# Gated block with convolutions, windowed attention and latent attention

A Trainium2 kernel in raw Bass, and a series of changes to it. Each change is traced through the code, then its result is given.

The kernel runs `L` layers over `S` sequences, one block of engine programs per pass, and normalises the rows, projects them, runs four gated branches into `cat`, and projects `cat` back. PE does the matmuls and transposes, the scalar engine the exponentials and the high parts of the split operands, the vector engine the low parts, maxima and gating, and Pool the inverse square roots in `brs`, `rsq` and `ors`. In the windowed attention, unit `u` uses slot `u % 2` of `Pd`, `PTd` and `tmpD`, and its output goes through PSUM bank `6 + u % 2`. Counting semaphores in `q` order the engines: a producer increments on completion, and a consumer waits for the count that its unit number gives.

## The inputs

The reference program's inputs, by name, type and shape:

~~~text
x_prompt: float32 [1, 1024, 1024]
x_sample: float32 [1, 1024, 1024]
g_pre: float32 [2, 1024]
g_post: float32 [2, 1024]
w_in: float32 [2, 1024, 3168]
w_out: float32 [2, 1024, 1024]
conv_a_w: float32 [2, 3, 256]
conv_a_b: float32 [2, 256]
mla_g_q: float32 [2, 192]
mla_w_q_up: float32 [2, 192, 384]
mla_g_kv: float32 [2, 128]
mla_w_kv_up: float32 [2, 128, 512]
conf_w_dw: float32 [2, 31, 256]
conf_b_dw: float32 [2, 256]
conf_ln_g: float32 [2, 256]
conf_ln_b: float32 [2, 256]
conf_w_pw: float32 [2, 256, 256]
swa_sink: float32 [2, 4]
rel_bias: float32 [32, 4]
~~~

## The kernel

This version passes the check below. Parts that the changes do not touch are left out, as marked.

~~~python
import math
from contextlib import ExitStack
import numpy as np
import concourse.bass as bass
from concourse import mybir
F32 = mybir.dt.float32
F32R = mybir.dt.float32r
ACT = mybir.ActivationFunctionType
ALU = mybir.AluOpType
AX = mybir.AxisListType
P = 128
D = 1024
T = 1024
L = 2
S = 2
KD = D // P
NT = T // P
HALF = 512
GW = D // 4
HD = 64
HEADS = GW // HD
NOPE, ROPE = 64, 32
QR, KVR = 3 * D // 16, D // 8
TAPS_A, TAPS_C = 3, 31
PAD_C = (TAPS_C - 1) // 2
BUCKETS, WINDOW, MAX_DIST = 32, 128, 128
EPS = 1e-6
NEG = -1e30
EARLY = 4
B_SCALE = (NOPE + ROPE) ** -0.5
D_SCALE = HD ** -0.5
CHUNKS = ["dq0", "dq1", "dk", "dv", "dg0", "dg1",
# ... lines 33 to 35 left out
C = {name: n for n, name in enumerate(CHUNKS)}
NC = len(CHUNKS)
LATER = ["pw0", "pw1", "bcast_kv", "dv_t", "bv0", "bv1", "rope", "rope_sw",
# ... lines 39 to 41 left out
RAW = CHUNKS[:16] + ["w_pw"] + CHUNKS[16:] + ["w_q", "w_kv"] + [f"w_out{k}" for k in range(KD)]
POS = {name: n for n, name in enumerate(RAW)}
RAWS = 3
STATS = 3
XS = 4
XP = 2
TH = ["dg0", "dg1", "cvb0", "cvb1", "cg0", "cg1", "ag0", "ag1", "bg0", "cz0", "cz1", "bg1"]
TH = {name: n + 1 for n, name in enumerate(TH)}
CAT = {"ag0": 0, "ag1": 1, "bg0": 2, "bg1": 3, "cg0": 4, "cg1": 5, "dg0": 6, "dg1": 7}
P_AW, P_AB = 0, 2 * TAPS_A
P_CW = P_AB + 2
P_CB = P_CW + 2 * TAPS_C
P_LG, P_LB = P_CB + 2, P_CB + 4
P_GQ, P_GKV = P_CB + 6, P_CB + 8
P_SINK = P_GKV + 1
P_N = P_SINK + HEADS
NB = HEADS * NT
W_OUT_AT = {NB * 5 // 8 + 2 * k: k for k in range(EARLY)}
class Chain:
    def __init__(self, eng, sem):
        self.eng, self.sem, self.n = eng, sem, 0
    def add(self, ins):
        self.n += 1
        ins.then_inc(self.sem, 1)
        return self.n
    def wait(self, n=None):
        n = self.n if n is None else n
        if n > 0:
            self.eng.wait_ge(self.sem, n)
def build(nc, x, w_in, w_out, w_q, w_kv, w_pw, par, g_pre, g_post, rel_bias, onehot, band, rope, y):
    with ExitStack() as ctx:
        base = nc.sbuf_base
        top = [(base + 63) // 64 * 64]
        def region(kb):
            at = top[0]
            top[0] += int(kb * 1024)
            assert top[0] <= nc.sbuf_usable_end, (top[0], nc.sbuf_usable_end)
            return at
        def at(name, shape, dt, addr):
            return nc.alloc_sbuf_tensor_at(name, shape, dt, offset=addr)
        def sem(name):
            return ctx.enter_context(nc.semaphore(name))
# ... lines 84 to 98 left out
        K = 1024
# ... lines 100 to 127 left out
        UP = T + 2 * PAD_C + 2
# ... lines 129 to 142 left out
        small = [r_small]
        def sm(name, cols, dt=F32, rows=P):
            t = at(name, [rows, cols], dt, small[0])
            small[0] += (4 * cols + 31) // 32 * 32
            assert small[0] <= top[0]
            return t
# ... lines 149 to 156 left out
        crs = sm("crs", NT)
        bvar = sm("bvar", 3 * NT)
        brs = sm("brs", 2 * NT)
        rsq = sm("rsq", NT)
        ngs = sm("ngs", HEADS)
        oss = sm("oss", NT)
        ors = sm("ors", NT)
        dmx = sm("dmx", 4)
        dnm = sm("dnm", 4)
        des = sm("des", 4)
        dsm = sm("dsm", 4)
        dex = sm("dex", 4)
        drc = sm("drc", 4 * NT)
        bmx = sm("bmx", NB)
        bnb = sm("bnb", NB)
        bsm = sm("bsm", NB)
        brc = sm("brc", NB)
        tmpD = at("tmpD", [P, 2, P], F32, r_pw)
        rbD = at("rbD", [P, 2, P], F32, r_pw + K)
        tmpB = at("tmpB", [P, 2, 256], F32, r_pw)
        rbB = at("rbB", [P, 2, 256], F32, r_pw + 2 * K)
        junk = at("junk", [P, D], F32, r_b + 8 * K)
        oh = at("oh", [BUCKETS, 512], F32, r_cat)
        rb = at("rb", [BUCKETS, HEADS], F32, r_cat + 2 * K)
        bandT = at("bandT", [HEADS, 512], F32, r_cat + 4 * K)
        bvec = at("bvec", [HEADS, 512], F32, r_cat + 6 * K)
        ps = ctx.enter_context(nc.psum_tensor("ps", [P, 8, 512], F32))
        vec_dram = nc.dram_tensor("bias_by_distance", (HEADS, P, 512), F32, kind="Internal")
        p_ld, p_st, p_rd, p_id, p_mm, p_bv = (sem(n) for n in ("p_ld", "p_st", "p_rd", "p_id", "p_mm", "p_bv"))
        with nc.Block() as block:
            @block.gpsimd
            def _(pool):
                pool.memset(ident[:, :], 0.0).then_inc(p_id, 1)
                pool.memset(ones[:, :], 1.0)
                pool.memset(expo[:, :], -0.5)
                pool.wait_ge(p_id, 1)
                pool.affine_select(out=ident[:, :], in_=ident[:, :], compare_op=ALU.not_equal, fill=1.0,
                                   base=0, pattern=[[-1, P]], channel_multiplier=1).then_inc(p_id, 1)
            @block.sync
            def _(sp):
# ... lines 197 to 200 left out
                sp.wait_ge(p_bv, 1)
                sp.dma_start(vec_dram.ap(), bvec[:, :].unsqueeze(1).broadcast_to([HEADS, P, 512])).then_inc(p_st, 16)
                sp.wait_ge(p_st, 16)
                sp.dma_start(bias[:, :, :], bass.AP(vec_dram, P - 1, [[511, P], [512 * P, HEADS], [1, 384]])
                             ).then_inc(p_rd, 16)
                for n in range(XP):
                    sp.dma_start(xp[:, n, :], x[0, n * P:(n + 1) * P, :]).then_inc(p_rd, 16)
                sp.dma_start(gpre[:, :], g_pre[0:1].broadcast_to([P, D])).then_inc(p_rd, 16)
                for i in range(RAWS):
                    sp.dma_start(raw[:, i, :], w_in[0, i]).then_inc(p_rd, 16)
                sp.dma_start(parT[:, :], par[0]).then_inc(p_rd, 16)
                sp.wait_ge(p_rd, 16 * (2 + XP + 1 + RAWS + 1))
            @block.tensor
            def _(pe):
                pe.wait_ge(p_ld, 48)
                pe.matmul(ps[0:HEADS, 0, :], rb[:, :], oh[:, :], start=True, stop=True).then_inc(p_mm, 1)
            @block.vector
            def _(dve):
                dve.wait_ge(p_mm, 1)
                dve.tensor_tensor(bvec[:, :], ps[0:HEADS, 0, :], bandT[:, :], ALU.add).then_inc(p_bv, 1)
        names = ("next_ld gpost_ld sq_ok rs_ok xn_ok xt_ok hhi hlo whi wlo ch_done th_ok th_used "
                 "pads_ok own_dve own_act own_pool conv_own conv_ok st_cp mcol_ok xc_ok xsq_ok cvar_ok crs_ok y_ok "
                 "chi_ok clo_ok st_b bsq_ok bstat_ok brs_ok dst_hi dst_lo vd_hi vd_lo lat_hi lat_lo kr_ok "
                 "ke_hi ke_lo ko_ok zero_ok ds_mm ds_ok dm_ok de_ok dr_ok dt_mm dpt_hi dpt_lo do_mm do_tmp do_ok "
                 "rbc_ok vb_hi vb_lo qr_ok qr_hi qr_lo kt_ok k_hi k_lo q_hi q_lo qrope_ok "
                 "bs_mm bm_ok be_ok br_ok bt_mm bpt_hi bpt_lo bo_mm bo_tmp bo_ok "
                 "chi2 clo2 o_mm osq_ok ovar_ok ors_ok o1_ok o2_ok "
                 "free0 free1").split()
        q = {n: sem(n) for n in names}
        x_ld = [sem(f"x_ld{i}") for i in range(XS)]
        y_st = [sem(f"y_st{i}") for i in range(XS)]
        w_ld = [sem(f"w_ld{i}") for i in range(RAWS)]
        per_pass = list(q.values()) + x_ld + y_st + w_ld
        read_by = {"dv_t": ("vd_lo", 1), "bv0": ("vb_lo", NT // 2), "bv1": ("vb_lo", NT)}
        for p in range(2):
            read_by |= {f"bk{p}": ("kt_ok", p + 1), f"bqn{p}": ("q_lo", 2 * p + 2),
# ... lines 237 to 244 left out
        def x_tile(n):
            return xp[:, n, :] if n < XP else xs[:, (n - XP) % XS, :]
        def x_landed(n):
            return x_ld[(n - XP) % XS], 16 * ((n - XP) // XS + 1)
        def residual_landed(n):
            before = len([m for m in range(XP, NT) if (m - XP) % XS == n % XS])
            return x_ld[n % XS], 16 * (before + n // XS + 1)
        def free_at(name):
            s_, value = read_by[name]
            return q[s_], value
        def pair(c):
            return ps[:, 2 * (c % 2):2 * (c % 2) + 2, :].rearrange("p b n -> p (b n)")
        def chunk_ps(name):
            return pair(C[name])
        def keys(n):
            k0, k1 = max(0, n - 1), min(NT - 1, n + 1)
            return k0, k1 - k0 + 1, (k0 - n + 1) * P
        DU = [(n, kv) for n in range(NT) for kv in range(2)]
        CONV_STEPS = {C["cg0"] + i: t for i, t in enumerate(
            np.array_split(np.arange(TAPS_C), C["bq0"] - C["cg0"]))}
        with nc.Fori(0, L) as layer:
          with nc.Fori(0, S) as seq:
            with nc.Block() as block:
                @block.sync
                def _(sp):
                    lay = bass.ds(layer, 1)
                    sq_ = bass.ds(seq, 1)
                    def load_g(src, s_):
                        sp.dma_start(gvec[:, :], src[lay].broadcast_to([P, D])).then_inc(s_, 16)
                    def load_x(src, n, slot):
                        sp.dma_start(xs[:, slot, :], src[sq_, n * P:(n + 1) * P, :]
                                     .rearrange("o p d -> (o p) d")).then_inc(x_ld[slot], 16)
                    def load_norm(src):
                        for n in range(XP, NT):
                            if n >= XP + XS:
                                sp.wait_ge(q["xt_ok"], n - XS + 1)
                            load_x(src, n, (n - XP) % XS)
                    def prefetch(src, seq_, lay_):
                        for n in range(XP):
                            sp.dma_start(xp[:, n, :], src[seq_, n * P:(n + 1) * P, :].rearrange("o p d -> (o p) d")
                                         ).then_inc(q["next_ld"], 16)
                        sp.dma_start(gpre[:, :], g_pre[lay_].broadcast_to([P, D])).then_inc(q["next_ld"], 16)
                        for i in range(RAWS):
                            sp.dma_start(raw[:, i, :], w_in[lay_, i].rearrange("o p n -> (o p) n")
                                         ).then_inc(q["next_ld"], 16)
                        sp.dma_start(parT[:, :], par[lay_].rearrange("o p c -> (o p) c")).then_inc(q["next_ld"], 16)
# ... lines 291 to 314 left out
                    def residual(src):
                        for n in range(NT):
                            if n < XS:
                                sp.wait_ge(q["bs_mm"], NB)
                            else:
                                sp.wait_ge(y_st[n % XS], 16)
                            load_x(src, n, n % XS)
                            if n >= 1:
                                store(n - 1)
                    def store(n):
                        sp.wait_ge(q["o2_ok"], n + 1)
                        sp.dma_start(y[sq_, n * P:(n + 1) * P, :].rearrange("o p d -> (o p) d"),
                                     xs[:, n % XS, :]).then_inc(y_st[n % XS], 16)
# ... lines 328 to 344 left out
                def _(pe):
                    mm, tr = pe.matmul, pe.transpose
                    three = ((0, 0), (0, 1), (1, 0))
                    def x_transpose(n):
                        pe.wait_ge(q["xn_ok"], n + 1)
                        if n >= 2:
                            pe.wait_ge(q["hlo"], n - 1)
                        b = 4 + 2 * (n % 2)
                        for k in range(KD):
                            last = tr(ps[:, b + k // 4, k % 4 * P:(k % 4 + 1) * P],
                                      x_tile(n)[:, k * P:(k + 1) * P], ident[:, :])
                        last.then_inc(q["xt_ok"], 1)
                    def wait_pair(c):
                        if c >= 2:
                            pe.wait_ge(*free_at(by_number[c - 2]))
# ... lines 360 to 372 left out
                    def column_sums(bank, col, parts):
                        for n in range(NT):
                            for j, t in enumerate(parts):
                                last = mm(ps[:, bank, col + n:col + n + 1], t[:, n * P:(n + 1) * P],
                                          ones[0:t.shape[0], 0:1], start=(j == 0), stop=(j == len(parts) - 1))
                        return last
                    def spread(dst, src):
                        for n in range(NT):
                            last = tr(dst[:, n * P:(n + 1) * P], src[:, n:n + 1].broadcast_to([P, P]),
                                      ident[:, :])
                        return last
# ... lines 384 to 415 left out
                    for m in range(2):
# ... lines 417 to 426 left out
                        last.then_inc(q["ch_done"], 1)
                    pe.wait_ge(q["brs_ok"], 1)
                    wait_pair(C["bcast_kv"])
                    spread(chunk_ps("bcast_kv"), brs[:, NT:2 * NT]).then_inc(q["ch_done"], 1)
# ... lines 431 to 435 left out
                    def d_scores(u):
                        n, kv = DU[u]
                        k0, nk, _ = keys(n)
                        if u >= 2:
                            pe.wait_ge(q["ds_ok"], u - 1)
                        else:
                            pe.wait_ge(*free_at(("dv_t", "bcast_kv")[u]))
                        for g in range(2):
                            for part in range(2):
                                last = mm(ps[:, 2 * (u % 2) + g, 0:nk * P],
                                          Qst[:, 2 * kv + g, n * P:(n + 1) * P],
                                          Kst[:, kv, part, k0 * P:(k0 + nk) * P],
                                          start=(part == 0), stop=(part == 1))
                        last.then_inc(q["ds_mm"], 1)
                    def d_transpose(u):
                        n, kv = DU[u]
                        _, nk, _ = keys(n)
                        pe.wait_ge(q["de_ok"], u + 1)
                        if u >= 1:
                            pe.wait_ge(q["dpt_lo"], u)
                        else:
                            pe.wait_ge(q["y_ok"], 2)
                        for b in range(nk):
                            for g in range(2):
                                last = tr(bank45[:, (2 * b + g) * P:(2 * b + g + 1) * P],
                                          Pd[:, u % 2, g, b * P:(b + 1) * P], ident[:, :])
                        last.then_inc(q["dt_mm"], 1)
                    def d_out(u):
                        n, kv = DU[u]
                        k0, nk, _ = keys(n)
                        if u >= 2:
                            pe.wait_ge(q["do_ok"], u - 1)
                        pe.wait_ge(q["dr_ok"], u + 1)
                        for g in range(2):
                            tr(ps[:, 6 + u % 2, (2 + g) * P:(3 + g) * P],
                               drc[:, 2 * u + g:2 * u + g + 1].broadcast_to([P, P]), ident[:, :])
                        pe.wait_ge(q["dpt_lo"], u + 1)
                        for b in range(nk):
                            for part in range(2):
                                last = mm(ps[:, 6 + u % 2, 0:2 * P], Vd[:, k0 + b, kv, :, :],
                                          PTd[:, u % 2, part, b * 2 * P:(b + 1) * 2 * P],
                                          start=(b == 0 and part == 0), stop=(b == nk - 1 and part == 1))
                        last.then_inc(q["do_mm"], 1)
                    pe.wait_ge(q["dst_lo"], 8)
                    pe.wait_ge(q["vd_lo"], 1)
                    pe.wait_ge(q["bstat_ok"], 3)
                    NU = len(DU)
                    for i in range(NU + 2):
                        if i < NU:
# ... lines 485 to 490 left out
                    for c, t0 in (("bv0", 0), ("bv1", NT // 2)):
                        pe.wait_ge(q["ds_ok"], NU)
                        wait_pair(C[c])
                        for i in range(NT // 2):
# ... lines 495 to 525 left out
                    def b_scores(u):
                        h, i = divmod(u, NT)
                        if i == 0:
                            pe.wait_ge(q["k_lo"], h + 1)
                            pe.wait_ge(q["q_lo"], h + 1)
                            pe.wait_ge(q["qrope_ok"], h + 1)
                            pe.wait_ge(q["ko_ok"], 1)
                            pe.wait_ge(q["zero_ok"], 2)
                        if u % (2 * NT) < 2:
                            p = u // (2 * NT)
# ... lines 536 to 545 left out
                    def b_transpose(u):
                        pe.wait_ge(q["be_ok"], u + 1)
                        for half in range(2):
                            if u >= 1:
                                pe.wait_ge(q["bpt_lo"], 2 * u + half - 1)
                            else:
                                pe.wait_ge(q["dpt_lo"], NU)
                            for k in range(NT // 2):
                                col = half * HALF + k * P
                                last = tr(ps[:, 4 + half, k * P:(k + 1) * P], Pb[:, u % 2, col:col + P], ident[:, :])
                            last.then_inc(q["bt_mm"], 1)
                    def b_out(w, half):
                        h = 2 * w // NT
                        bank = ps[:, 6 + w % 2, :]
                        if half == 0:
                            if w >= 2:
                                pe.wait_ge(q["bo_ok"], w - 1)
                            else:
                                pe.wait_ge(q["do_ok"], NU)
                            pe.wait_ge(q["br_ok"], 2 * w + 2)
                            for i in range(2):
# ... lines 567 to 601 left out
                def _(pool):
                    own = Chain(pool, q["own_pool"])
                    def rsqrt(dst, src, signal):
                        pool.tensor_tensor(dst, src, expo[:, 0:src.shape[1]], ALU.pow).then_inc(signal, 1)
                    for n in range(NT):
                        pool.wait_ge(q["sq_ok"], n + 1)
                        own.add(pool.tensor_scalar(ss[:, n:n + 1], ss[:, n:n + 1], 1.0 / D, EPS, ALU.mult, ALU.add))
                        own.wait()
                        rsqrt(rs[:, n:n + 1], ss[:, n:n + 1], q["rs_ok"])
                    pool.wait_ge(q["cvar_ok"], 1)
                    rsqrt(crs[:, :], cvar[:, :], q["crs_ok"])
                    pool.wait_ge(q["bstat_ok"], 3)
                    own.add(pool.tensor_tensor(brs[:, 0:NT], bvar[:, 0:NT], expo[:, :], ALU.pow))
                    rsqrt(brs[:, NT:2 * NT], bvar[:, 2 * NT:3 * NT], q["brs_ok"])
                    own.wait()
                    pool.tensor_scalar(rsq[:, :], brs[:, 0:NT], B_SCALE, None, ALU.mult).then_inc(q["brs_ok"], 1)
                    for n in range(NT):
                        pool.wait_ge(q["ovar_ok"], n + 1)
                        rsqrt(ors[:, n:n + 1], oss[:, n:n + 1], q["ors_ok"])
                @block.scalar
                def _(act):
                    own = Chain(act, q["own_act"])
                    bank45 = ps[:, 4:6, :].rearrange("p b n -> p (b n)")
                    def square_x(n):
                        if n >= XP:
                            act.wait_ge(*x_landed(n))
                        if n >= 1:
                            act.wait_ge(q["sq_ok"], n)
                        act.activation(junk[:, :], x_tile(n), ACT.Square,
                                       accum_out=ss[:, n:n + 1]).then_inc(q["sq_ok"], 1)
                    def h_hi(n):
                        act.wait_ge(q["xt_ok"], n + 1)
                        b = 4 + 2 * (n % 2)
                        act.activation(hT[:, 0, :, n * P:(n + 1) * P],
                                       ps[:, b:b + 2, :].rearrange("p b (k t) -> p (b k) t", t=P),
                                       ACT.Copy).then_inc(q["hhi"], 1)
                    def split_hi(name):
                        i = POS[name]
# ... lines 640 to 653 left out
                        else:
# ... lines 655 to 657 left out
                            dst = woR[int(name[5:])][:, 0, :]
                        act.activation(dst, src, ACT.Copy).then_inc(q["whi"], 1)
                    def tanh_half(name, src):
                        n = TH[name]
                        if n > 1:
                            act.wait_ge(q["th_used"], n - 1)
                        return act.activation(th[:, :], src, ACT.Tanh, scale=0.5).then_inc(q["th_ok"], 1)
                    def evacuate(name):
# ... lines 666 to 680 left out
                        else:
                            if name == "bq0":
                                act.wait_ge(*free_at("ag1"))
                            dst = rawB[:, C[name] - C["bq0"], :]
                        act.activation(dst, chunk_ps(name), ACT.Copy).then_inc(free_at(name)[0], 1)
                    def b_square(j):
                        rows = (P, QR - P, P)[j]
                        act.wait_ge(*free_at(("bq0", "bq1", "bkv")[j]))
                        if j:
                            act.wait_ge(q["st_b"], j)
                        act.activation(aC[0:rows, :], rawB[0:rows, j, :], ACT.Square).then_inc(q["bsq_ok"], 1)
# ... lines 692 to 700 left out
                    for c, name in enumerate(CHUNKS):
# ... lines 702 to 714 left out
                        if name == "bg0":
# ... lines 716 to 718 left out
                            for j in range(2):
                                act.wait_ge(q["th_used"], TH[f"cz{j}"])
                                if j == 0:
                                    act.wait_ge(q["st_cp"], 3)
                                act.activation(cHi[:, j, :], accC[:, j, :], ACT.Copy).then_inc(q["chi_ok"], 1)
                    act.wait_ge(q["ch_done"], NC)
                    for j, rows, dst in ((0, P, qlR[:, 0, 0, :]), (1, QR - P, qlR[0:QR - P, 1, 0, :]), (2, P, kvR[:, 0, :])):
                        act.activation(dst, rawB[0:rows, j, :], ACT.Copy,
                                       scale=parT[0:rows, P_GQ + j:P_GQ + j + 1]).then_inc(q["lat_hi"], 1)
                    for h in range(HEADS):
                        r = HD * (h % 2)
                        act.activation(Qst[r:r + HD, h, :], rawD[r:r + HD, h // 2, :], ACT.Copy).then_inc(q["dst_hi"], 1)
                    for kv in range(2):
                        r = HD * kv
                        for r2 in range(0, P, HD):
                            act.activation(Kst[r2:r2 + HD, kv, 0, :], rawD[r:r + HD, 2, :], ACT.Copy).then_inc(q["dst_hi"], 1)
                    act.wait_ge(q["ch_done"], C["bcast_kv"] + 1)
                    act.activation(rbc[:, :], chunk_ps("bcast_kv"), ACT.Copy).then_inc(free_at("bcast_kv")[0], 1)
                    act.wait_ge(q["ch_done"], C["dv_t"] + 1)
                    act.activation(Vd[:, :, :, 0, :], chunk_ps("dv_t").rearrange("p (t v d) -> p t v d", t=NT, v=2),
                                   ACT.Copy).then_inc(q["vd_hi"], 1)
                    act.wait_ge(q["kr_ok"], 1)
                    act.wait_ge(q["dst_lo"], 8)
                    act.activation(Ke[HD:HD + ROPE, 0, :], rawB[HD:HD + ROPE, 1, :], ACT.Copy).then_inc(q["ke_hi"], 1)
                    act.wait_ge(q["ke_lo"], 1)
                    act.activation(Ko[ROPE:2 * ROPE, :, :], Ke[HD:HD + ROPE, :, :].bitcast(F32), ACT.Copy).then_inc(q["ko_ok"], 1)
                    act.wait_ge(q["lat_lo"], 3)
                    split_hi("w_q")
                    split_hi("w_kv")
                    def d_exp(u):
                        n, kv = DU[u]
                        _, nk, _ = keys(n)
                        s2 = 2 * (u % 2)
                        act.wait_ge(q["dm_ok"], u + 1)
                        for g in range(2):
                            act.activation(Pd[:, u % 2, g, 0:nk * P], Pd[:, u % 2, g, 0:nk * P], ACT.Exp,
                                           bias=dnm[:, s2 + g:s2 + g + 1], accum_out=dsm[:, s2 + g:s2 + g + 1])
                        act.activation(dex[:, s2:s2 + 2], des[:, s2:s2 + 2], ACT.Exp).then_inc(q["de_ok"], 1)
                    def d_hi(u):
                        n, kv = DU[u]
                        _, nk, _ = keys(n)
                        act.wait_ge(q["dt_mm"], u + 1)
                        if u >= 2:
                            act.wait_ge(q["do_mm"], u - 1)
                        act.activation(PTd[:, u % 2, 0, 0:nk * 2 * P], bank45[:, 0:nk * 2 * P], ACT.Copy).then_inc(q["dpt_hi"], 1)
                    def d_half(u):
                        act.wait_ge(q["do_mm"], u + 1)
                        if u == 0:
                            act.wait_ge(q["ch_done"], C["pw1"] + 1)
                        if u >= 2:
                            act.wait_ge(q["do_ok"], u - 1)
                        b = ps[:, 6 + u % 2, :]
                        act.activation(tmpD[0:HD, u % 2, :], b[HD:P, 0:P], ACT.Copy)
                        act.activation(tmpD[HD:P, u % 2, :], b[0:HD, P:2 * P], ACT.Copy)
                        act.activation(rbD[0:HD, u % 2, :], b[0:HD, 2 * P:3 * P], ACT.Copy)
                        act.activation(rbD[HD:P, u % 2, :], b[HD:P, 3 * P:4 * P], ACT.Copy).then_inc(q["do_tmp"], 1)
                    NU = len(DU)
                    for i in range(NU + 3):
                        if 1 <= i <= NU:
                            d_hi(i - 1)
                        if i < NU:
                            d_exp(i)
                        if 2 <= i <= NU + 1:
                            d_half(i - 2)
                    act.wait_ge(q["brs_ok"], 2)
                    for n in range(NT):
                        name = ("bv0", "bv1")[2 * n // NT]
                        i = n % (NT // 2)
                        if i == 0:
                            act.wait_ge(q["ch_done"], C[name] + 1)
                        act.activation(Vb[:, n, :, 0, :], chunk_ps(name)[:, i * GW:(i + 1) * GW]
                                       .rearrange("p (h d) -> p h d", d=HD), ACT.Copy,
                                       scale=brs[:, NT + n:NT + n + 1]).then_inc(q["vb_hi"], 1)
                    act.wait_ge(q["qr_ok"], 1)
                    act.activation(qrR[:, 0, :], qrF[:, 0, :], ACT.Copy).then_inc(q["qr_hi"], 1)
                    def head_hi(p):
                        act.wait_ge(q["kt_ok"], p + 1)
                        act.activation(Ke[0:HD, 0, :], krt[0:HD, :], ACT.Copy).then_inc(q["k_hi"], 1)
                        act.activation(Ko[HD:P, 0, :], krt[HD:P, :], ACT.Copy).then_inc(q["k_hi"], 1)
                        name = f"bqn{p}"
                        act.wait_ge(q["ch_done"], C[name] + 1)
                        act.activation(Qe[0:HD, 0, :], chunk_ps(name)[0:HD, :], ACT.Copy).then_inc(q["q_hi"], 1)
                        act.activation(Qo[HD:P, 0, :], chunk_ps(name)[HD:P, :], ACT.Copy).then_inc(q["q_hi"], 1)
                    def b_exp(u):
                        act.wait_ge(q["bm_ok"], u + 1)
                        if u >= 2:
                            act.wait_ge(q["bt_mm"], 2 * u - 2)
                        elif u == 0:
                            act.wait_ge(q["qr_lo"], 1)
                        act.activation(Pb[:, u % 2, :], pair(u), ACT.Exp, bias=bnb[:, u:u + 1],
                                       scale=rsq[:, u % NT:u % NT + 1], accum_out=bsm[:, u:u + 1]).then_inc(q["be_ok"], 1)
                    def b_hi(u):
                        w = u // 2
                        if w >= 2:
                            act.wait_ge(q["bo_mm"], w - 1)
                        for half in range(2):
                            act.wait_ge(q["bt_mm"], 2 * u + half + 1)
                            act.activation(PTb[:, w % 2, 0, half * NT // 2:(half + 1) * NT // 2, u % 2 * P:(u % 2 + 1) * P],
                                           ps[:, 4 + half, :].rearrange("p (k t) -> p k t", t=P), ACT.Copy
                                           ).then_inc(q["bpt_hi"], 1)
                    def b_half(w):
                        h = 2 * w // NT
                        act.wait_ge(q["bo_mm"], w + 1)
                        if w >= 2:
                            act.wait_ge(q["bo_ok"], w - 1)
                        r, o = ((0, HD), (HD, 0))[h % 2]
                        b = ps[:, 6 + w % 2, :]
                        act.activation(tmpB[r:r + HD, w % 2, :], b[o:o + HD, 0:256], ACT.Copy)
                        act.activation(rbB[r:r + HD, w % 2, :], b[r:r + HD, 256:512], ACT.Copy).then_inc(q["bo_tmp"], 1)
                    def cat_hi(n):
                        if n >= 2:
                            act.wait_ge(q["o_mm"], n - 1)
                        act.activation(catR[:, n % 2, 0, :, :], cat[:, :, n * P:(n + 1) * P], ACT.Copy).then_inc(q["chi2"], 1)
                    head_hi(0)
                    for i in range(NB + 4):
# ... lines 834 to 859 left out
                def _(dve):
# ... lines 861 to 864 left out
                    def minus(dst, a, hi):
                        return tt(dst, a, hi.bitcast(F32), ALU.subtract)
                    def norm_x(n):
                        dve.wait_ge(q["rs_ok"], n + 1)
                        stt(x_tile(n), x_tile(n), rs[:, n:n + 1], gpre[:, :],
                            ALU.mult, ALU.mult).then_inc(q["xn_ok"], 1)
                    def h_lo(n):
                        dve.wait_ge(q["hhi"], n + 1)
                        b = 4 + 2 * (n % 2)
                        minus(hT[:, 1, :, n * P:(n + 1) * P],
                              ps[:, b:b + 2, :].rearrange("p b (k t) -> p (b k) t", t=P),
                              hT[:, 0, :, n * P:(n + 1) * P]).then_inc(q["hlo"], 1)
# ... lines 877 to 892 left out
                    def gate(name):
                        dve.wait_ge(q["th_ok"], TH[name])
                        stt(cat[:, CAT[name], :], th[:, :], 1.0, chunk_ps(name), ALU.add, ALU.mult
                            ).then_inc(q["th_used"], 1)
# ... lines 897 to 1015 left out
                    own.add(tt(rawB[k_r, 1, :], rawB[k_r, 1, :], ropeT[k_r, 0, :], ALU.mult))
                    own.wait()
                    tt(rawB[k_r, 1, :], rawB[k_r, 1, :], krt[k_r, :], ALU.add).then_inc(q["kr_ok"], 1)
                    for h in range(HEADS):
                        r = HD * (h % 2)
# ... lines 1021 to 1023 left out
                    for kv in range(2):
                        r = HD * kv
                        for r2 in range(0, P, HD):
                            minus(Kst[r2:r2 + HD, kv, 1, :], rawD[r:r + HD, 2, :], Kst[r:r + HD, kv, 0, :]).then_inc(q["dst_lo"], 1)
                    dve.wait_ge(q["vd_hi"], 1)
                    minus(Vd[:, :, :, 1, :], chunk_ps("dv_t").rearrange("p (t v d) -> p t v d", t=NT, v=2),
                          Vd[:, :, :, 0, :]).then_inc(q["vd_lo"], 1)
                    dve.wait_ge(q["ke_hi"], 1)
                    minus(Ke[k_r, 1, :], rawB[k_r, 1, :], Ke[k_r, 0, :]).then_inc(q["ke_lo"], 1)
                    dve.memset(Ko[0:ROPE, :, :].bitcast(F32), 0.0).then_inc(q["zero_ok"], 1)
                    dve.memset(Qo[0:ROPE, :, :].bitcast(F32), 0.0).then_inc(q["zero_ok"], 1)
                    split_lo("w_q")
                    split_lo("w_kv")
                    def d_max(u):
                        n, kv = DU[u]
                        k0, nk, b0 = keys(n)
                        s2 = 2 * (u % 2)
                        dve.wait_ge(q["ds_mm"], u + 1)
                        if u >= 2:
                            dve.wait_ge(q["dt_mm"], u - 1)
                        stt(Pd[:, u % 2, :, 0:nk * P], ps[:, s2:s2 + 2, 0:nk * P], D_SCALE,
                            bias[:, 2 * kv:2 * kv + 2, b0:b0 + nk * P], ALU.mult, ALU.add).then_inc(q["ds_ok"], 1)
                        dve.wait_ge(q["ds_ok"], u + 1)
                        own.add(dve.tensor_reduce(dmx[:, s2:s2 + 2], Pd[:, u % 2, :, 0:nk * P], AX.X, ALU.max))
                        own.wait()
                        own.add(stt(dnm[:, s2:s2 + 2], dmx[:, s2:s2 + 2], -1.0, ngs[:, 2 * kv:2 * kv + 2], ALU.mult, ALU.min))
                        own.wait()
                        tt(des[:, s2:s2 + 2], dnm[:, s2:s2 + 2], parT[:, P_SINK + 2 * kv:P_SINK + 2 * kv + 2],
                           ALU.add).then_inc(q["dm_ok"], 1)
                    def d_recip(u):
                        s2 = 2 * (u % 2)
                        dve.wait_ge(q["de_ok"], u + 1)
                        own.add(tt(dsm[:, s2:s2 + 2], dsm[:, s2:s2 + 2], dex[:, s2:s2 + 2], ALU.add))
                        own.wait()
                        dve.reciprocal(drc[:, 2 * u:2 * u + 2], dsm[:, s2:s2 + 2]).then_inc(q["dr_ok"], 1)
                    def d_lo(u):
                        n, kv = DU[u]
                        _, nk, _ = keys(n)
                        dve.wait_ge(q["dpt_hi"], u + 1)
                        minus(PTd[:, u % 2, 1, 0:nk * 2 * P], bank45[:, 0:nk * 2 * P],
                              PTd[:, u % 2, 0, 0:nk * 2 * P]).then_inc(q["dpt_lo"], 1)
                    def d_combine(u):
                        n, kv = DU[u]
                        dve.wait_ge(q["do_tmp"], u + 1)
                        b, t = ps[:, 6 + u % 2, :], tmpD[:, u % 2, :]
                        own.add(tt(t[0:HD, :], b[0:HD, 0:P], t[0:HD, :], ALU.add))
                        own.add(tt(t[HD:P, :], b[HD:P, P:2 * P], t[HD:P, :], ALU.add))
                        own.wait()
                        own.add(tt(t, t, rbD[:, u % 2, :], ALU.mult))
                        own.wait()
                        y_ = cat[:, 6 + kv, n * P:(n + 1) * P]
                        stt(y_, t, 0.5, y_, ALU.mult, ALU.mult).then_inc(q["do_ok"], 1)
                    NU = len(DU)
                    for i in range(NU + 3):
                        if i < NU:
                            d_max(i)
                        if 1 <= i <= NU:
                            d_recip(i - 1)
                            d_lo(i - 1)
                        if 2 <= i <= NU + 1:
                            d_combine(i - 2)
                    dve.wait_ge(q["brs_ok"], 2)
                    for n in range(NT):
                        name = ("bv0", "bv1")[2 * n // NT]
                        i = n % (NT // 2)
                        dve.wait_ge(q["vb_hi"], (n | 1) + 1)
                        stt(Vb[:, n, :, 1, :], chunk_ps(name)[:, i * GW:(i + 1) * GW].rearrange("p (h d) -> p h d", d=HD),
                                brs[:, NT + n:NT + n + 1], Vb[:, n, :, 0, :].bitcast(F32), ALU.mult, ALU.subtract
                                ).then_inc(q["vb_lo"], 1)
                    dve.wait_ge(q["ch_done"], C["rope"] + 1)
                    tt(qrF[:, 0, :], chunk_ps("rope"), ropeT[:, 0, :], ALU.mult).then_inc(free_at("rope")[0], 1)
                    dve.wait_ge(q["ch_done"], C["rope_sw"] + 1)
                    tt(qrF[:, 1, :], chunk_ps("rope_sw"), ropeT[:, 1, :], ALU.mult).then_inc(free_at("rope_sw")[0], 1)
                    dve.wait_ge(*free_at("rope"))
                    dve.wait_ge(*free_at("rope_sw"))
                    tt(qrF[:, 0, :], qrF[:, 0, :], qrF[:, 1, :], ALU.add).then_inc(q["qr_ok"], 1)
                    dve.wait_ge(q["qr_hi"], 1)
                    minus(qrR[:, 1, :], qrF[:, 0, :], qrR[:, 0, :]).then_inc(q["qr_lo"], 1)
                    dve.wait_ge(q["qr_lo"], 1)
                    def head_lo(p):
# ... lines 1104 to 1107 left out
                        else:
                            own.wait()
                            dve.wait_ge(q["kr_ok"], 1)
                            dve.wait_ge(*free_at("bcast_kv"))
                        tt(krt[:, :], chunk_ps(name), rbc[:, :], ALU.mult).then_inc(q["kt_ok"], 1)
                        for j, h in enumerate((2 * p, 2 * p + 1)):
                            Q, r = ((Qe, HD), (Qo, ROPE))[j]
# ... lines 1115 to 1122 left out
                    def b_max(u):
                        dve.wait_ge(q["bs_mm"], u + 1)
                        own.add(dve.tensor_reduce(bmx[:, u:u + 1], pair(u), AX.X, ALU.max))
                        own.wait()
                        ts(bnb[:, u:u + 1], bmx[:, u:u + 1], rsq[:, u % NT:u % NT + 1], -1.0,
                           ALU.mult, ALU.mult).then_inc(q["bm_ok"], 1)
                    def b_lo(u):
                        w = u // 2
                        for half in range(2):
                            dve.wait_ge(q["bpt_hi"], 2 * u + half + 1)
                            dst = PTb[:, w % 2, :, half * NT // 2:(half + 1) * NT // 2, u % 2 * P:(u % 2 + 1) * P]
                            minus(dst[:, 1], ps[:, 4 + half, :].rearrange("p (k t) -> p k t", t=P), dst[:, 0]
                                  ).then_inc(q["bpt_lo"], 1)
                    def b_recip(u):
                        dve.wait_ge(q["be_ok"], u + 1)
                        dve.reciprocal(brc[:, u:u + 1], bsm[:, u:u + 1]).then_inc(q["br_ok"], 1)
                    def b_combine(w):
                        h, i = divmod(2 * w, NT)
# ... lines 1141 to 1144 left out
                        own.add(tt(t, b[rows, 0:256], t, ALU.add))
                        own.wait()
                        own.add(tt(t, t, rbB[rows, w % 2, :], ALU.mult))
                        own.wait()
                        y_ = cat[rows, 2 + h // 2, i * P:(i + 2) * P]
                        stt(y_, t, 0.5, y_, ALU.mult, ALU.mult).then_inc(q["bo_ok"], 1)
                    def cat_lo(n):
                        dve.wait_ge(q["chi2"], n + 1)
                        minus(catR[:, n % 2, 1, :, :], cat[:, :, n * P:(n + 1) * P], catR[:, n % 2, 0, :, :]).then_inc(q["clo2"], 1)
# ... lines 1154 to 1186 left out
def _buckets(rel):
    half = BUCKETS // 2
    exact = half // 2
    n = np.abs(rel)
    large = exact + (np.log(np.maximum(n, 1) / exact) / math.log(MAX_DIST / exact) * (half - exact)).astype(np.int32)
    large = np.minimum(large, half - 1)
    return (rel > 0).astype(np.int32) * half + np.where(n < exact, n, large).astype(np.int32)
def _constants():
    dist = np.arange(512) - 255
    onehot = (np.arange(BUCKETS)[:, None] == _buckets(dist)[None, :]).astype(np.float32)
    band = np.broadcast_to(np.where(np.abs(dist) <= WINDOW, 0.0, NEG).astype(np.float32), (HEADS, 512))
    inv = np.float32(10000.0) ** (-np.arange(0, ROPE, 2, dtype=np.float32) / np.float32(ROPE))
    ang = np.arange(T, dtype=np.float32)[None, :] * inv[:, None]
    cos, sin = np.cos(ang), np.sin(ang)
    rope = np.stack([np.tile(np.concatenate([cos, cos]), (4, 1)), np.tile(np.concatenate([-sin, sin]), (4, 1))])
    return onehot, np.ascontiguousarray(band), rope.astype(np.float32)
# ... lines 1203 to 1215 left out
def _q_columns():
    h = np.arange(HEADS)[:, None] * (NOPE + ROPE)
    rot = NOPE + np.arange(ROPE)
    return np.concatenate([(h + np.arange(NOPE)).ravel(), (h + rot).ravel(), (h + np.roll(rot, -(ROPE // 2))).ravel()])
def _kv_columns():
    h = np.arange(HEADS)[:, None] * 2 * HD
    return np.concatenate([(h + np.arange(HD)).ravel(), (h + HD + np.arange(HD)).ravel()])
def kernel(x_prompt, x_sample, g_pre, g_post, w_in, w_out, conv_a_w, conv_a_b, mla_g_q, mla_w_q_up,
# ... lines 1224 to 1230 left out
    def blocks(a):
        return a.reshape(L, -1, 2, P).transpose(0, 3, 2, 1).reshape(L, P, -1)
# ... lines 1233 to 1254 left out
    ins = [nc.dram_tensor(n, a.shape, mybir.dt.from_np(a.dtype), kind="ExternalInput").ap() for n, a in arrays.items()]
    y = nc.dram_tensor("y", (S, T, D), F32, kind="ExternalOutput").ap()
# ... lines 1257 to 1260 left out
~~~

## The check

Each version is built for the chip and then run in the instruction-level simulator with its race detector on. The run must end, and the outputs must be finite and agree with the reference within bounds. A version can fail by a data race (a PSUM bank conflict among them), a semaphore race, a deadlock, NaN or inf, wrong values, a read of memory that it has not written, or a refusal by the build. The simulator fills memory that was never written with NaN and refuses most reads of bytes that still belong to an earlier tile.

## Change 1, to the kernel above

~~~diff
--- before.py
+++ after.py
@@ -780,7 +780,6 @@
                             d_exp(i)
                         if 2 <= i <= NU + 1:
                             d_half(i - 2)
-                    act.wait_ge(q["brs_ok"], 2)
                     for n in range(NT):
                         name = ("bv0", "bv1")[2 * n // NT]
                         i = n % (NT // 2)
~~~

The change removes the scalar engine's wait for `brs_ok` to reach 2 ahead of the `Vb` high-part copies, and the vector engine keeps its own. Two things are to be checked: whether Pool's write of `brs[:, NT:2 * NT]` is ordered before the scalar engine reads it as `scale`, and whether Pool's write of `rsq` is ordered before `b_exp` reads it.

Pool writes the second half of `brs` with `rsqrt(brs[:, NT:2 * NT], bvar[:, 2 * NT:3 * NT], q["brs_ok"])`, the first of two increments of `brs_ok`. PE waits at `pe.wait_ge(q["brs_ok"], 1)` and only then issues `spread(chunk_ps("bcast_kv"), brs[:, NT:2 * NT]).then_inc(q["ch_done"], 1)`. The scalar engine awaits that increment at `act.wait_ge(q["ch_done"], C["bcast_kv"] + 1)`, ahead of its `rbc` copy and earlier in its stream than the `Vb` loop. Pool's write therefore precedes every `scale=brs[:, NT + n:NT + n + 1]`.

`rsq` is Pool's next write and carries `brs_ok` to 2. The vector engine's `dve.wait_ge(q["brs_ok"], 2)` stands ahead of its `Vb` loop, and `b_max` follows in the same stream. `b_exp(u)` begins with `act.wait_ge(q["bm_ok"], u + 1)`, and `bm_ok` is incremented by the very instruction of `b_max(u)` that reads `rsq`. The scalar engine's read of `rsq[:, u % NT:u % NT + 1]` is thus behind Pool's write by way of the vector engine.

Verdict: it passes the check.

Result: the version passed the check.

## Change 2, on top of change 1

~~~diff
--- before.py
+++ after.py
@@ -166,13 +166,12 @@
         des = sm("des", 4)
         dsm = sm("dsm", 4)
         dex = sm("dex", 4)
-        drc = sm("drc", 4 * NT)
+        drc = sm("drc", 4)
         bmx = sm("bmx", NB)
         bnb = sm("bnb", NB)
         bsm = sm("bsm", NB)
         brc = sm("brc", NB)
         tmpD = at("tmpD", [P, 2, P], F32, r_pw)
-        rbD = at("rbD", [P, 2, P], F32, r_pw + K)
         tmpB = at("tmpB", [P, 2, 256], F32, r_pw)
         rbB = at("rbB", [P, 2, 256], F32, r_pw + 2 * K)
         junk = at("junk", [P, D], F32, r_b + 8 * K)
@@ -221,7 +220,7 @@
         names = ("next_ld gpost_ld sq_ok rs_ok xn_ok xt_ok hhi hlo whi wlo ch_done th_ok th_used "
                  "pads_ok own_dve own_act own_pool conv_own conv_ok st_cp mcol_ok xc_ok xsq_ok cvar_ok crs_ok y_ok "
                  "chi_ok clo_ok st_b bsq_ok bstat_ok brs_ok dst_hi dst_lo vd_hi vd_lo lat_hi lat_lo kr_ok "
-                 "ke_hi ke_lo ko_ok zero_ok ds_mm ds_ok dm_ok de_ok dr_ok dt_mm dpt_hi dpt_lo do_mm do_tmp do_ok "
+                 "ke_hi ke_lo ko_ok zero_ok ds_mm ds_ok dm_ok de_ok dr_ok dp_ok dt_mm dpt_hi dpt_lo do_mm do_tmp do_ok "
                  "rbc_ok vb_hi vb_lo qr_ok qr_hi qr_lo kt_ok k_hi k_lo q_hi q_lo qrope_ok "
                  "bs_mm bm_ok be_ok br_ok bt_mm bpt_hi bpt_lo bo_mm bo_tmp bo_ok "
                  "chi2 clo2 o_mm osq_ok ovar_ok ors_ok o1_ok o2_ok "
@@ -463,13 +462,9 @@
                     def d_out(u):
                         n, kv = DU[u]
                         k0, nk, _ = keys(n)
+                        pe.wait_ge(q["dpt_lo"], u + 1)
                         if u >= 2:
                             pe.wait_ge(q["do_ok"], u - 1)
-                        pe.wait_ge(q["dr_ok"], u + 1)
-                        for g in range(2):
-                            tr(ps[:, 6 + u % 2, (2 + g) * P:(3 + g) * P],
-                               drc[:, 2 * u + g:2 * u + g + 1].broadcast_to([P, P]), ident[:, :])
-                        pe.wait_ge(q["dpt_lo"], u + 1)
                         for b in range(nk):
                             for part in range(2):
                                 last = mm(ps[:, 6 + u % 2, 0:2 * P], Vd[:, k0 + b, kv, :, :],
@@ -615,6 +610,14 @@
                     rsqrt(brs[:, NT:2 * NT], bvar[:, 2 * NT:3 * NT], q["brs_ok"])
                     own.wait()
                     pool.tensor_scalar(rsq[:, :], brs[:, 0:NT], B_SCALE, None, ALU.mult).then_inc(q["brs_ok"], 1)
+                    for u, (n, kv) in enumerate(DU):
+                        _, nk, _ = keys(n)
+                        pool.wait_ge(q["dr_ok"], u + 1)
+                        pool.tensor_scalar(Pd[:, u % 2, 0, 0:nk * P], Pd[:, u % 2, 0, 0:nk * P],
+                                           drc[:, 2 * (u % 2):2 * (u % 2) + 1], None, ALU.mult)
+                        pool.tensor_scalar(Pd[:, u % 2, 1, 0:nk * P], Pd[:, u % 2, 1, 0:nk * P],
+                                           drc[:, 2 * (u % 2) + 1:2 * (u % 2) + 2], None,
+                                           ALU.mult).then_inc(q["dp_ok"], 1)
                     for n in range(NT):
                         pool.wait_ge(q["ovar_ok"], n + 1)
                         rsqrt(ors[:, n:n + 1], oss[:, n:n + 1], q["ors_ok"])
@@ -769,15 +772,13 @@
                             act.wait_ge(q["do_ok"], u - 1)
                         b = ps[:, 6 + u % 2, :]
                         act.activation(tmpD[0:HD, u % 2, :], b[HD:P, 0:P], ACT.Copy)
-                        act.activation(tmpD[HD:P, u % 2, :], b[0:HD, P:2 * P], ACT.Copy)
-                        act.activation(rbD[0:HD, u % 2, :], b[0:HD, 2 * P:3 * P], ACT.Copy)
-                        act.activation(rbD[HD:P, u % 2, :], b[HD:P, 3 * P:4 * P], ACT.Copy).then_inc(q["do_tmp"], 1)
+                        act.activation(tmpD[HD:P, u % 2, :], b[0:HD, P:2 * P], ACT.Copy).then_inc(q["do_tmp"], 1)
                     NU = len(DU)
                     for i in range(NU + 3):
+                        if i < NU:
+                            d_exp(i)
                         if 1 <= i <= NU:
                             d_hi(i - 1)
-                        if i < NU:
-                            d_exp(i)
                         if 2 <= i <= NU + 1:
                             d_half(i - 2)
                     for n in range(NT):
@@ -1054,7 +1055,7 @@
                         dve.wait_ge(q["de_ok"], u + 1)
                         own.add(tt(dsm[:, s2:s2 + 2], dsm[:, s2:s2 + 2], dex[:, s2:s2 + 2], ALU.add))
                         own.wait()
-                        dve.reciprocal(drc[:, 2 * u:2 * u + 2], dsm[:, s2:s2 + 2]).then_inc(q["dr_ok"], 1)
+                        dve.reciprocal(drc[:, s2:s2 + 2], dsm[:, s2:s2 + 2]).then_inc(q["dr_ok"], 1)
                     def d_lo(u):
                         n, kv = DU[u]
                         _, nk, _ = keys(n)
@@ -1068,8 +1069,6 @@
                         own.add(tt(t[0:HD, :], b[0:HD, 0:P], t[0:HD, :], ALU.add))
                         own.add(tt(t[HD:P, :], b[HD:P, P:2 * P], t[HD:P, :], ALU.add))
                         own.wait()
-                        own.add(tt(t, t, rbD[:, u % 2, :], ALU.mult))
-                        own.wait()
                         y_ = cat[:, 6 + kv, n * P:(n + 1) * P]
                         stt(y_, t, 0.5, y_, ALU.mult, ALU.mult).then_inc(q["do_ok"], 1)
                     NU = len(DU)
@@ -1077,11 +1076,13 @@
                         if i < NU:
                             d_max(i)
                         if 1 <= i <= NU:
-                            d_recip(i - 1)
-                            d_lo(i - 1)
+                            d_lo_u = i - 1
+                        if i < NU:
+                            d_recip(i)
+                        if 1 <= i <= NU:
+                            d_lo(d_lo_u)
                         if 2 <= i <= NU + 1:
                             d_combine(i - 2)
-                    dve.wait_ge(q["brs_ok"], 2)
                     for n in range(NT):
                         name = ("bv0", "bv1")[2 * n // NT]
                         i = n % (NT // 2)
~~~

The change has Pool multiply `Pd` by a four-column `drc`, drops the `rbD` path, reorders `d_exp` and `d_recip`, and removes the vector engine's `brs_ok` wait. Two things are to be checked: whether `d_transpose(u)` reads `Pd` only after Pool has scaled it, and whether `d_recip` rewrites a `drc` slot only after Pool has read its earlier value.

At unit 0 `n` is 0 and `nk` is 2. Pool rewrites 256 columns of `Pd[:, 0, 0]` and of `Pd[:, 0, 1]` after `pool.wait_ge(q["dr_ok"], u + 1)`, then raises `dp_ok` to 1. `d_transpose(0)` reads the same slot in four transposes after `pe.wait_ge(q["de_ok"], u + 1)` and `pe.wait_ge(q["y_ok"], 2)`; no printed line waits on `dp_ok`. `d_exp(0)` raises `de_ok` to 1, which frees PE and `d_recip(0)` alike. `d_recip(0)` raises `dr_ok`, and Pool writes while PE reads. Neither waits on the other, so Pool's write of `Pd` races with PE's read.

`drc` now has two slots of two columns, and `d_recip(2)` rewrites slot 0. The `dt_mm` wait in `d_max(2)` covers `d_transpose(0)`, which waits for nothing from Pool, so Pool's read of `drc` is unordered too. With no wait for `brs_ok` at 2 left, `b_max` also reads `rsq` unordered. Those faults lie at unit 2 and after the `Pd` loop; the clash on `Pd` comes first, at unit 0.

Verdict: it fails with a data race.

Result: the version failed with a data race.

~~~text
RaceCondition: Single-core race (core 0)
WRITE(Pd_61) without proper synchronization with prior op READ(Pd_61) which is PE instruction #1386, but this WRITE is only synchronized with PE instructions through #1381.
Prior Instruction I-2165 :  PE Matmult wait:S[y_ok]>=2 out=[dt.float32@ps_set+2048:[[4096, 128], [1, 128]]] in=[dt.float32@ident_97_set:[[128, 128], [1, 128]], dt.float32@Pd_61_set:[[1536, 128], [1, 128]]] start_tensor_calc=True stop_tensor_calc=True is_transpose=True tile_size=(128, 128) tile_position=(0, 0) 
[cut]
~~~

## Change 3, to the kernel above

~~~diff
--- before.py
+++ after.py
@@ -1082,7 +1082,6 @@
                             d_lo(i - 1)
                         if 2 <= i <= NU + 1:
                             d_combine(i - 2)
-                    dve.wait_ge(q["brs_ok"], 2)
                     for n in range(NT):
                         name = ("bv0", "bv1")[2 * n // NT]
                         i = n % (NT // 2)
~~~

The change removes the vector engine's wait for `brs_ok` to reach 2 ahead of the `Vb` low-part loop, and the scalar engine keeps its own. Two things are to be checked: whether Pool's write of `rsq` is ordered before `b_max` reads it, and whether the `vb_hi` wait orders Pool's write of `brs[:, NT:2 * NT]` before the vector engine reads it.

Pool increments `brs_ok` twice: once with the `rsqrt` into `brs[:, NT:2 * NT]`, once with the `tensor_scalar` into `rsq`. A count of 2 means that both writes are complete. The scalar engine keeps `act.wait_ge(q["brs_ok"], 2)` ahead of its eight `Vb` copies, and each copy increments `vb_hi` by 1.

The vector engine opens its `Vb` loop with `dve.wait_ge(q["vb_hi"], (n | 1) + 1)`, which asks for 2 at `n` equal to 0 and for 8 at the end. In the printed lines those copies alone raise `vb_hi`, so a count of 2 comes from two copies that the scalar engine issued after its own wait. `b_max` stands later in the vector engine's stream than this loop, so its read of `rsq[:, u % NT:u % NT + 1]` follows Pool's write.

The same wait precedes each `stt` that takes `brs[:, NT + n:NT + n + 1]`. The first of them has `vb_hi` at 2, hence `brs_ok` at 2, hence `brs[:, NT:2 * NT]` written. The order runs from Pool through the scalar engine to the vector engine.

Verdict: it passes the check.

Result: the version passed the check.

## Change 4, on top of change 3

~~~diff
--- before.py
+++ after.py
@@ -780,7 +780,6 @@
                             d_exp(i)
                         if 2 <= i <= NU + 1:
                             d_half(i - 2)
-                    act.wait_ge(q["brs_ok"], 2)
                     for n in range(NT):
                         name = ("bv0", "bv1")[2 * n // NT]
                         i = n % (NT // 2)
~~~

The change removes the scalar engine's wait for `brs_ok` to reach 2 ahead of the `Vb` copies, in a version whose vector engine has no such wait. Two things are to be checked: whether Pool's write of `rsq` is ordered before `b_max` and `b_exp` read it, and whether the `bcast_kv` chain orders `brs[:, NT:2 * NT]` before the `Vb` copies.

Pool writes `brs[:, NT:2 * NT]` and raises `brs_ok` to 1, waits for its own chain, then writes `rsq` and raises `brs_ok` to 2. The version it starts from waited for 2 only on the scalar engine. With that line gone, the printed wait on `brs_ok` that remains is `pe.wait_ge(q["brs_ok"], 1)`, which the first increment satisfies. Pool's next signal after `rsq` is `ors_ok`, behind `pool.wait_ge(q["ovar_ok"], n + 1)`, in the output phase.

So `vb_hi`, which the vector engine awaits, now carries no knowledge of `rsq`. `b_max(0)` waits for `bs_mm` and its own chain, then computes `bnb` from `rsq[:, u % NT:u % NT + 1]`. That read is unordered against Pool's write of `rsq`. `b_exp(0)` reads `rsq` too, but only after `bm_ok`, so the read in `b_max` is met first.

`brs[:, NT:2 * NT]` is safe: PE's wait at 1 precedes its `bcast_kv` spread, and the scalar engine waits for `C["bcast_kv"] + 1` on `ch_done` before the `Vb` copies. The race is on `rsq`.

Verdict: it fails with a data race.

Result: the version failed with a data race.

~~~text
RaceCondition: Single-core race (core 0)
READ(rsq_108) without proper synchronization with prior op WRITE(rsq_108) which is Pool instruction #30, but this READ is only synchronized with Pool instructions through #29.
Prior Instruction I-3997 :  PL TensorScalarPtr wait:S[own_pool]>=9 out=[dt.float32@rsq_108_set:[[8, 128], [1, 8]]] in=[dt.float32@brs_107_set:[[16, 128], [1, 8]], 0.10206207261596575] op0=AluOpType.mult reverse0=False op1=AluOpType.bypass reverse1=False apply_transpose=False is_tensor_scalar_addr=False is_scalar_tensor_tensor=False is_tensor_tensor_scan=False negate_second_output=False  update:S[brs_ok]++1
[cut]
~~~

## Change 5, to the kernel above

This one passes the check and is taken as given; a later change starts from it.

~~~diff
--- before.py
+++ after.py
@@ -221,7 +221,7 @@
         names = ("next_ld gpost_ld sq_ok rs_ok xn_ok xt_ok hhi hlo whi wlo ch_done th_ok th_used "
                  "pads_ok own_dve own_act own_pool conv_own conv_ok st_cp mcol_ok xc_ok xsq_ok cvar_ok crs_ok y_ok "
                  "chi_ok clo_ok st_b bsq_ok bstat_ok brs_ok dst_hi dst_lo vd_hi vd_lo lat_hi lat_lo kr_ok "
-                 "ke_hi ke_lo ko_ok zero_ok ds_mm ds_ok dm_ok de_ok dr_ok dt_mm dpt_hi dpt_lo do_mm do_tmp do_ok "
+                 "ke_hi ke_lo ko_ok zero_ok ds_mm ds_ok dm_ok de_ok dr_ok dp_ok dt_mm dpt_hi dpt_lo do_mm do_tmp do_ok "
                  "rbc_ok vb_hi vb_lo qr_ok qr_hi qr_lo kt_ok k_hi k_lo q_hi q_lo qrope_ok "
                  "bs_mm bm_ok be_ok br_ok bt_mm bpt_hi bpt_lo bo_mm bo_tmp bo_ok "
                  "chi2 clo2 o_mm osq_ok ovar_ok ors_ok o1_ok o2_ok "
~~~

## Change 6, on top of change 3

~~~diff
--- before.py
+++ after.py
@@ -1069,8 +1069,6 @@
                         own.add(tt(t[0:HD, :], b[0:HD, 0:P], t[0:HD, :], ALU.add))
                         own.add(tt(t[HD:P, :], b[HD:P, P:2 * P], t[HD:P, :], ALU.add))
                         own.wait()
-                        own.add(tt(t, t, rbD[:, u % 2, :], ALU.mult))
-                        own.wait()
                         y_ = cat[:, 6 + kv, n * P:(n + 1) * P]
                         stt(y_, t, 0.5, y_, ALU.mult, ALU.mult).then_inc(q["do_ok"], 1)
                     NU = len(DU)
@@ -1078,8 +1076,11 @@
                         if i < NU:
                             d_max(i)
                         if 1 <= i <= NU:
-                            d_recip(i - 1)
-                            d_lo(i - 1)
+                            d_lo_u = i - 1
+                        if i < NU:
+                            d_recip(i)
+                        if 1 <= i <= NU:
+                            d_lo(d_lo_u)
                         if 2 <= i <= NU + 1:
                             d_combine(i - 2)
                     for n in range(NT):
~~~

The change drops the multiplication by `rbD` from `d_combine` and makes the vector engine run `d_recip(i)` before `d_lo(i - 1)`. Two things are to be checked: whether the reciprocal of the softmax sum reaches what `d_combine` writes to `cat`, and whether the `de_ok` wait in `d_recip(i)` can be met while the scalar engine runs `d_hi(i - 1)` before `d_exp(i)`.

`d_exp(u)` leaves the row sums of the exponentials in `dsm` and the sink term in `dex`; `d_recip(u)` adds them and puts the reciprocal in `drc`. `d_out(u)` spreads `drc` into columns 256 to 511 of bank `6 + u % 2`, and `d_half(u)` copies those to `rbD`. The printed reader of `rbD` was the deleted `tt(t, t, rbD[:, u % 2, :], ALU.mult)`. `Pd` itself is never divided, so `PTd` and the `Vd` product are unnormalised. `d_combine` now goes from the sum of halves straight to `stt(y_, t, 0.5, y_, ALU.mult, ALU.mult)`. Each query of `cat[:, 6 + kv, ...]` is left multiplied by its own sum, taken over up to 384 columns plus the sink.

The `de_ok` wait in `d_recip(i)` needs `d_exp(i)`, which follows `d_hi(i - 1)`. `d_hi(i - 1)` needs `dt_mm` at `i` and `do_mm` at `i - 2`. `d_transpose(i - 1)` asks `dpt_lo` for `i - 1` and `d_out(i - 3)` for `i - 2`, both below what the postponed `d_lo(i - 1)` supplies. No circle forms; the run ends with a branch that lacks its softmax divisor.

Verdict: it gives wrong values.

Result: the version gave wrong values.

~~~text
output 0 (1, 1024, 1024): relative error 5.746e-01 (under 2e-2 is asked for); farthest at (0, 69, 349): 16.542104721069336 for -10.156034469604492
output 1 (1, 1024, 1024): relative error 5.621e-01 (under 2e-2 is asked for); farthest at (0, 562, 907): -20.370323181152344 for 4.582974910736084
~~~

## Change 7, on top of change 5

~~~diff
--- before.py
+++ after.py
@@ -172,7 +172,6 @@
         bsm = sm("bsm", NB)
         brc = sm("brc", NB)
         tmpD = at("tmpD", [P, 2, P], F32, r_pw)
-        rbD = at("rbD", [P, 2, P], F32, r_pw + K)
         tmpB = at("tmpB", [P, 2, 256], F32, r_pw)
         rbB = at("rbB", [P, 2, 256], F32, r_pw + 2 * K)
         junk = at("junk", [P, D], F32, r_b + 8 * K)
@@ -450,7 +449,7 @@
                     def d_transpose(u):
                         n, kv = DU[u]
                         _, nk, _ = keys(n)
-                        pe.wait_ge(q["de_ok"], u + 1)
+                        pe.wait_ge(q["dp_ok"], u + 1)
                         if u >= 1:
                             pe.wait_ge(q["dpt_lo"], u)
                         else:
@@ -463,13 +462,9 @@
                     def d_out(u):
                         n, kv = DU[u]
                         k0, nk, _ = keys(n)
+                        pe.wait_ge(q["dpt_lo"], u + 1)
                         if u >= 2:
                             pe.wait_ge(q["do_ok"], u - 1)
-                        pe.wait_ge(q["dr_ok"], u + 1)
-                        for g in range(2):
-                            tr(ps[:, 6 + u % 2, (2 + g) * P:(3 + g) * P],
-                               drc[:, 2 * u + g:2 * u + g + 1].broadcast_to([P, P]), ident[:, :])
-                        pe.wait_ge(q["dpt_lo"], u + 1)
                         for b in range(nk):
                             for part in range(2):
                                 last = mm(ps[:, 6 + u % 2, 0:2 * P], Vd[:, k0 + b, kv, :, :],
@@ -615,6 +610,14 @@
                     rsqrt(brs[:, NT:2 * NT], bvar[:, 2 * NT:3 * NT], q["brs_ok"])
                     own.wait()
                     pool.tensor_scalar(rsq[:, :], brs[:, 0:NT], B_SCALE, None, ALU.mult).then_inc(q["brs_ok"], 1)
+                    for u, (n, kv) in enumerate(DU):
+                        _, nk, _ = keys(n)
+                        pool.wait_ge(q["dr_ok"], u + 1)
+                        pool.tensor_scalar(Pd[:, u % 2, 0, 0:nk * P], Pd[:, u % 2, 0, 0:nk * P],
+                                           drc[:, 2 * (u % 2):2 * (u % 2) + 1], None, ALU.mult)
+                        pool.tensor_scalar(Pd[:, u % 2, 1, 0:nk * P], Pd[:, u % 2, 1, 0:nk * P],
+                                           drc[:, 2 * (u % 2) + 1:2 * (u % 2) + 2], None,
+                                           ALU.mult).then_inc(q["dp_ok"], 1)
                     for n in range(NT):
                         pool.wait_ge(q["ovar_ok"], n + 1)
                         rsqrt(ors[:, n:n + 1], oss[:, n:n + 1], q["ors_ok"])
@@ -769,18 +772,15 @@
                             act.wait_ge(q["do_ok"], u - 1)
                         b = ps[:, 6 + u % 2, :]
                         act.activation(tmpD[0:HD, u % 2, :], b[HD:P, 0:P], ACT.Copy)
-                        act.activation(tmpD[HD:P, u % 2, :], b[0:HD, P:2 * P], ACT.Copy)
-                        act.activation(rbD[0:HD, u % 2, :], b[0:HD, 2 * P:3 * P], ACT.Copy)
-                        act.activation(rbD[HD:P, u % 2, :], b[HD:P, 3 * P:4 * P], ACT.Copy).then_inc(q["do_tmp"], 1)
+                        act.activation(tmpD[HD:P, u % 2, :], b[0:HD, P:2 * P], ACT.Copy).then_inc(q["do_tmp"], 1)
                     NU = len(DU)
                     for i in range(NU + 3):
+                        if i < NU:
+                            d_exp(i)
                         if 1 <= i <= NU:
                             d_hi(i - 1)
-                        if i < NU:
-                            d_exp(i)
                         if 2 <= i <= NU + 1:
                             d_half(i - 2)
-                    act.wait_ge(q["brs_ok"], 2)
                     for n in range(NT):
                         name = ("bv0", "bv1")[2 * n // NT]
                         i = n % (NT // 2)
@@ -1055,7 +1055,7 @@
                         dve.wait_ge(q["de_ok"], u + 1)
                         own.add(tt(dsm[:, s2:s2 + 2], dsm[:, s2:s2 + 2], dex[:, s2:s2 + 2], ALU.add))
                         own.wait()
-                        dve.reciprocal(drc[:, 2 * u:2 * u + 2], dsm[:, s2:s2 + 2]).then_inc(q["dr_ok"], 1)
+                        dve.reciprocal(drc[:, s2:s2 + 2], dsm[:, s2:s2 + 2]).then_inc(q["dr_ok"], 1)
                     def d_lo(u):
                         n, kv = DU[u]
                         _, nk, _ = keys(n)
@@ -1069,8 +1069,6 @@
                         own.add(tt(t[0:HD, :], b[0:HD, 0:P], t[0:HD, :], ALU.add))
                         own.add(tt(t[HD:P, :], b[HD:P, P:2 * P], t[HD:P, :], ALU.add))
                         own.wait()
-                        own.add(tt(t, t, rbD[:, u % 2, :], ALU.mult))
-                        own.wait()
                         y_ = cat[:, 6 + kv, n * P:(n + 1) * P]
                         stt(y_, t, 0.5, y_, ALU.mult, ALU.mult).then_inc(q["do_ok"], 1)
                     NU = len(DU)
@@ -1078,11 +1076,13 @@
                         if i < NU:
                             d_max(i)
                         if 1 <= i <= NU:
-                            d_recip(i - 1)
-                            d_lo(i - 1)
+                            d_lo_u = i - 1
+                        if i < NU:
+                            d_recip(i)
+                        if 1 <= i <= NU:
+                            d_lo(d_lo_u)
                         if 2 <= i <= NU + 1:
                             d_combine(i - 2)
-                    dve.wait_ge(q["brs_ok"], 2)
                     for n in range(NT):
                         name = ("bv0", "bv1")[2 * n // NT]
                         i = n % (NT // 2)
~~~

The change has Pool scale `Pd` by `drc` ahead of `d_transpose`, drops the `rbD` path, reorders `d_exp` and `d_recip`, and removes both `brs_ok` waits ahead of the `Vb` loops. Two things are to be checked: whether Pool's write of `rsq` is ordered before `b_max` and `b_exp`, and whether the waits on `de_ok`, `dr_ok`, `dp_ok` and `dpt_lo` form no cycle.

Pool writes `rsq`, then runs the new loop, whose second `tensor_scalar` raises `dp_ok`. By the Trainium skill's "GPSIMD Engine Reference", a core finishes its share of one instruction before starting the next, and completion needs all eight cores; `dp_ok` at 1 therefore means that `rsq`, and `brs` before it, is written. `d_transpose(0)` waits for that and raises `dt_mm`, `d_hi(0)` waits for `dt_mm` and raises `dpt_hi`, and `d_lo(0)` waits for `dpt_hi`. Both engines pass this in unit 0, before the `Vb` loops, `b_max` and `b_exp`.

Unit `u` runs `d_max(u)`, `d_exp(u)`, `d_recip(u)`, Pool, `d_transpose(u)`, `d_hi(u)`, `d_lo(u)`, through `dm_ok`, `de_ok`, `dr_ok`, `dp_ok`, `dt_mm`, `dpt_hi`. The scalar engine now issues `d_exp(i)` before `d_hi(i - 1)`, as the vector engine issues `d_recip(i)` before `d_lo(i - 1)`. `d_transpose(u)` asks `dpt_lo` for `u`, from `d_lo(u - 1)`, which needs units up to `u - 1` and, of unit `u`, the scores, `d_max(u)`, `d_exp(u)` and `d_recip(u)` ahead of it. Every wait points to an earlier step. `d_max(u + 2)` awaits `dt_mm` at `u + 1`, so the `Pd` and `drc` slots are rewritten after Pool is done.

Verdict: it passes the check.

Result: the version passed the check.
